# A change to a kernel

A Trainium2 kernel in raw Bass. Each change is traced through the code before it is run; then its result is given, and at the end why.

## The inputs

From the reference program:

~~~python
D_MODEL = 1024
BATCH = 1
SEQ = 512
DEPTH = 1
HEAD_DIM = 64
H_NSA = 4
H_DIL = 6
H_SB = 6
DIL_PAIRS = ((128, 1), (512, 4), (2048, 16))
N_DIL_GROUPS = len(DIL_PAIRS)
H_PER_DIL = H_DIL // N_DIL_GROUPS
CMP_LEN = 32
CMP_STRIDE = 16
CMP_HIDDEN = 128
SEL_BLOCK = 64
SEL_TOPK = 16
WIN_NSA = 512
Q_BLOCK = 128
D_FF = 4 * D_MODEL
N_SOFTMAX_HEADS = H_NSA + H_DIL
RMS_EPS = 1e-6
NEG_INF = -1e30
FORCE_BONUS = 1e4
NSA_Q_W = H_NSA * HEAD_DIM
NSA_KV_W = 6 * HEAD_DIM
NSA_GATE_W = 3 * H_NSA
DIL_W = 3 * H_DIL * HEAD_DIM
SB_W = 3 * H_SB * HEAD_DIM
D_PROJ = NSA_Q_W + NSA_KV_W + NSA_GATE_W + DIL_W + SB_W
PROJ_SPLITS = (NSA_Q_W, NSA_Q_W + NSA_KV_W, NSA_Q_W + NSA_KV_W + NSA_GATE_W,
               NSA_Q_W + NSA_KV_W + NSA_GATE_W + DIL_W)
D_CAT = (H_NSA + H_PER_DIL + H_SB) * HEAD_DIM
DEPTH_2 = 2
CHUNK = 64
N_MIXERS = 2
RWKV_HEAD = 64
RWKV_HEADS = D_MODEL // RWKV_HEAD
DECAY_LORA = 64
AAA_LORA = 64
MV_LORA = 32
GATE_LORA = 160
GN_EPS = 64e-5
CONV_WIDTH = 31
def setup_inputs(seed=0):
    out = dict(first_inputs(seed))
    for name, value in second_inputs(seed + 1).items():
        if name != "x":
            out[name + "_2"] = value
    return out
def setup_inputs(seed=0):
    import zlib
    import numpy as np
    out = dict(_drawn_inputs(seed))
    spreads = {}
    factors = {'norm_mix': 3.493,
     'qk_gain_nsa': 8.0,
     'qk_gain_dil': 8.0,
     'cmp_pe': 2.995,
     'mem_norm_g_2': 8.0,
     'norm_xattn_g_2': 8.0,
     'rwkv_w1_2': 3.434,
     'rwkv_w2_2': 3.43,
     'rwkv_ln_g_2': 3.316,
     'rwkv_ln_b_2': 8.0,
     'conv_b_in_2': 7.59,
     'conv_dw_b_2': 4.285,
     'conv_ln_g_2': 2.875,
     'conv_ln_b_2': 8.0,
     'conv_b_out_2': 5.16}
    for name, (base, spread) in spreads.items():
        noise = np.random.default_rng([zlib.crc32(name.encode()), seed]).standard_normal(out[name].shape)
        drawn = base * np.exp(spread * noise) if base else spread * noise
        out[name] = jnp.asarray(drawn.astype(out[name].dtype))
    for name, factor in factors.items():
        out[name] = (out[name] * factor).astype(out[name].dtype)
    return out
~~~

## The kernel

This version passes the check below. Parts that the changes do not touch are left out, as marked.

~~~python
from contextlib import ExitStack
import numpy as np
import concourse.bass as bass
from concourse import mybir
F32 = mybir.dt.float32
F32R = mybir.dt.float32r
ACT = mybir.ActivationFunctionType
ALU = mybir.AluOpType
AX = mybir.AxisListType
P = 128
T = 512
D = 1024
KD = D // P
# ... lines 14 to 43 left out
CONST_SIZES = [("ident", 128), ("blockones", 128), ("negtri", 128), ("m4", 512), ("cum", 129), ("own", 2 * HEAD_TILES - 2 + 64),
               ("fan_scale", 1), ("fan_bias", 1),
               ("dist", 4 * 512), ("dist_cmp", 4 * 32),
               ("fan", HEAD_TILES * P), ("pick", 4 * HEAD_TILES - 2), ("spread", HEAD_TILES * P)]
CST = {}
_at = 0
for _n, _s in CONST_SIZES:
    CST[_n] = _at
    _at += _s
N_CONST = _at
N_KEEP = CST["dist"]
class Signal:
    def __init__(self, nc, name):
        self.sem = nc.alloc_semaphore(name)
# ... lines 58 to 62 left out
        self.sem, self.base = signal.sem, signal.base
# ... lines 64 to 75 left out
class Core:
    def __init__(self, nc):
# ... lines 78 to 80 left out
        self.chunk = 0
# ... lines 82 to 107 left out
    def cst(self, name, w):
        return self.consts[:, CST[name]:CST[name] + w]
# ... lines 110 to 118 left out
class Start:
    EPS = [1e-6, 64e-6, 64e-5, 1e-5, 1.0]
    def __init__(self, k, a, hs, st):
# ... lines 122 to 124 left out
        self.vecs, self.consts, self.made = k.marks("vecs_landed", "consts_landed", "made")
# ... lines 126 to 129 left out
        self.handed = self.marks[3]
# ... lines 131 to 144 left out
    def scalar(self, act):
# ... lines 146 to 148 left out
        act.dma_start(k.consts[:, :], self.a["consts"][:, 0:N_KEEP]).then_inc(self.consts.sem, 16)
# ... lines 150 to 160 left out
        act.wait_ge(self.consts.sem, self.consts(16))
# ... lines 162 to 194 left out
def open_ring(k, arena, n_chunks):
# ... lines 196 to 199 left out
    k.first, k.limit = k.chunk, k.chunk + n_chunks
# ... lines 201 to 219 left out
class Linear:
    def __init__(self, k, m_tiles, kt, src, act=None, vector=None, pool=None, width=T, feed=None, unroll=False,
# ... lines 222 to 230 left out
        self.marks = k.marks("chunk_used", "bank_free", "weights_hi", "weights_lo", "fed")
# ... lines 232 to 235 left out
        self.chunk, self.c0 = k.chunk, k.chunk - k.first
        self.n_split = min(N, k.limit - k.chunk - AHEAD)
        self.lead = k.lead
        self.n_load = min(N, k.limit - k.chunk - self.lead)
        self.ending = self.n_split < N
        self.raw, self.w, self.slots = k.raw, k.w, k.slots()
        k.chunk += N
# ... lines 243 to 249 left out
        if feed is not None:
            k.advance(kt, "fed")
    def sync(self, sp):
        used, free, hi_r, lo_r, fed = self.marks
        lead = self.lead
        def load(i, j):
# ... lines 256 to 260 left out
            at = self.chunk + j + lead
# ... lines 262 to 270 left out
    def tensor(self, pe):
        k, src, kt, per, width = self.k, self.src, self.kt, self.per, self.width
        used, free, hi_r, lo_r, fed = self.marks
# ... lines 274 to 293 left out
        for i in range(self.n_groups) if by_tile else passes(
# ... lines 295 to 297 left out
            if first_group and self.feed is not None:
                assert per == 1
                for q in range(kt):
                    pe.wait_ge(fed.sem, fed(q + 1))
# ... lines 302 to 350 left out
    def split_hi(self, e, i, n):
        used, free, hi_r, lo_r, fed = self.marks
# ... lines 353 to 357 left out
    def split_lo(self, e, i, n):
        used, free, hi_r, lo_r, fed = self.marks
# ... lines 360 to 363 left out
        used, through = self.marks[0], (m + 1) * self.kt
# ... lines 365 to 380 left out
    def scalar(self, e):
        k, per = self.k, self.per
        used, free, hi_r, lo_r, fed = self.marks
# ... lines 384 to 391 left out
        if self.norm:
# ... lines 393 to 395 left out
            e.activation(k.root[:, :], k.ps[:, 4 - self.bank, :], ACT.Sqrt, scale=1.0 / D, bias=k.bias[1e-6]
# ... lines 397 to 403 left out
    def gpsimd(self, e):
        k, per = self.k, self.per
        used, free, hi_r, lo_r, fed = self.marks
# ... lines 407 to 466 left out
class ClosingTile:
# ... lines 468 to 495 left out
    def sums(self, pe, h):
        product, added, squared, summed, root, inverse, spread = self.closing
# ... lines 498 to 502 left out
    def spreads(self, pe, h):
        k, (product, added, squared, summed, root, inverse, spread) = self.k, self.closing
# ... lines 505 to 507 left out
        mm.then_inc(spread.sem, 1)
# ... lines 509 to 519 left out
    def squares(self, act):
        k, (product, added, squared, summed, root, inverse, spread) = self.k, self.closing
        act.wait_ge(self.last.added.sem, self.last.added(KD - 2))
        for h in range(2):
# ... lines 524 to 526 left out
            act.activation(k.root[:, 2 * h:2 * h + 2], k.ps[:, 4 + 2 * h:6 + 2 * h, 0], ACT.Sqrt, scale=1.0 / D,
# ... lines 528 to 544 left out
    def wait_spread(self, e, h):
        spread = self.closing[6]
        e.wait_ge(spread.sem, spread(h + 1))
# ... lines 548 to 550 left out
def residual(k, kt, src, tmp, per=1, bias=None, squares=True, gain=None, feed=None, early=None, bank=0, ready=None, prev=None,
# ... lines 552 to 610 left out
    stage.handed = lo_r
# ... lines 612 to 621 left out
        self.sp, self.at, self.gw, self.valid = tile("sb_sp", 2, 1280), tile("sb_at", 2, 1280), tile("gates_w", KD, 12), \
# ... lines 623 to 635 left out
        return Linear(self.k, N_PROJ, KD, hs, act=self.in_scalar, vector=self.in_vector, pool=self.in_pool,
                      fill=self.in_tensor, unroll=True, norm=True, ready=ready)
    def wait(self, e, name, n):
        e.wait_ge(self.s[name].sem, self.s[name](n))
    def done(self, ins, name, n=1):
        ins.then_inc(self.s[name].sem, n)
# ... lines 642 to 829 left out
def prepare_mixers(k, a, pr, vt, far, kc, vc):
# ... lines 831 to 833 left out
    tr, te, sq_r, ss_r, rt_r, inv_r, sp_r, nr, picked = k.sig(
        "transposed", "transposed_out", "squared", "heads_summed", "root", "inverse", "spread", "normed", "picks_loaded")
# ... lines 836 to 839 left out
    with k.tile("hn_sq", [P, 4, T], F32) as sq, k.tile("hn_rt", [P, 2, T], F32) as rt, \
# ... lines 841 to 845 left out
        def _(sp):
            c = CST["fan"]
            sp.dma_start(pos[:, :], a["cmp_pe"]).then_inc(placed.sem, 16)
            sp.dma_start(w1[:, :, :], a["cmp_w1"]).then_inc(ld.sem, 16)
            sp.dma_start(far[:, c - N_KEEP:], a["consts"][:, c:CST["pick"]]).then_inc(picked.sem, 16)
            sp.dma_start(w2[:, :], a["cmp_w2"]).then_inc(w2_ld.sem, 16)
            sp.dma_start(far[:, 0:c - N_KEEP], a["consts"][:, N_KEEP:c]).then_inc(k.sig("distances_loaded").sem, 16)
        @block.tensor
        def _(pe):
# ... lines 855 to 861 left out
            for t in range(n):
# ... lines 863 to 865 left out
                c, o = CST["own"] + 2 * HEAD_TILES - 2 - t // 2 * 2, 64 * (t % 2)
                pe.matmul(k.ps[o:o + 64, 0, :], k.consts[:, c:c + 64], sq[:, t % 4, :], start=(t < 2), stop=(t >= n - 2)
# ... lines 868 to 879 left out
            for t in range(n):
# ... lines 881 to 884 left out
                c = CST["fan"] - N_KEEP + t * P
# ... lines 886 to 1191 left out
def first_block(k, a):
    nc = k.nc
    with ExitStack() as outer:
# ... lines 1195 to 1197 left out
        with ExitStack() as mixers:
# ... lines 1199 to 1203 left out
            with ExitStack() as st:
# ... lines 1205 to 1207 left out
                run(k, start, projection.linear(hs, start.handed), projection)
                k.retire(*(f"x{m}_landed" for m in range(KD)))
            far = tile(mixers, "dist", CST["pick"] - N_KEEP)
# ... lines 1211 to 1229 left out
        up_down = mlp(k, room, hid, tmp, w_out.handed, recurrence.load)
# ... lines 1231 to 1255 left out
        stages.append(Linear(k, half, KD, k.ahead, act=act, vector=vector, norm=(n == 0), bank=4, prev=KD,
                             ready=ready if n == 0 else None))
# ... lines 1258 to 1263 left out
class Feed:
    def __init__(self, rec, i, whole, before=None):
        self.k, self.rec, self.i, self.whole, self.before = rec.k, rec, i, whole, before
        self.n = whole.shape[1]
        self.marks = rec.k.marks("mix_based", "mix_made", "fed_hi", "fed")
        self.handed = self.marks[3]
        rec.k.advance(KD, "mix_based", "mix_made", "fed_hi", "fed")
    def base(self, act, m):
        based, made, hi, fed = self.marks
        rec = self.rec
        rec.wait(act, "h_made", m + 1)
        if m >= self.n:
            act.wait_ge(fed.sem, fed(m - self.n + 1))
        act.activation(self.whole[:, m % self.n, :], rec.h[:, m, :], ACT.Copy, scale=rec.keep(self.i, m)).then_inc(based.sem, 1)
    def mix(self, v, m):
        based, made, hi, fed = self.marks
# ... lines 1280 to 1283 left out
    def rounded(self, act, m):
        based, made, hi, fed = self.marks
# ... lines 1286 to 1289 left out
    def rest(self, v, m):
        based, made, hi, fed = self.marks
        v.wait_ge(hi.sem, hi(m + 1))
        v.tensor_tensor(self.rec.xs.lo[:, m, :], self.whole[:, m % self.n, :], as_float(self.rec.xs.hi[:, m, :]), ALU.subtract
                        ).then_inc(fed.sem, 1)
# ... lines 1295 to 1373 left out
            self.feed.mix(v, m)
            if m:
                self.feed.rest(v, m - 1)
        self.feed.rest(v, KD - 1)
class Recurrence:
    C = NB
    MID = 64
    ORDER = (0, 4, 1, 5, 2, 6, 3, 7)
    SOON = 5
    def __init__(self, k, a, low):
        self.k, self.a = k, a
        at = lambda kb: Arena(k, low + 1024 * kb)
        self.xs = at(32).split("xs", KD, T)
        self.h, self.vv = at(64).tile("h", KD, T), at(64).tile("vv", KD, T)
        self.RA, self.decay = at(80).tile("RA", 2, KD, T), at(80).tile("decay", KD, NB, P)
        self.K, self.first = at(112).tile("K", KD, T), at(112).tile("xm_first", KD, T)
        self.rate, self.mixes = at(128).tile("rate", KD, T), at(128).tile("mixes", 6, T)
        s = at(144)
        self.inner_g, self.rt = s.tile("inner_g", 2, T), s.tile("kk_rt", T)
        self.sm, self.omka, self.keeps = s.tile("sm", KD, 12), s.tile("one_minus_ka", KD), s.tile("one_minus_mu", 48)
        self.picks = s.tile("picks", 4 * HEAD_TILES - 2)
        s = at(151)
        self.lora_a = at(151).tile("lora_a", KD, 288)
        self.xm, self.sq, self.wb = s.tile("xm", 4, T), s.tile("sqk", 2, T), s.tile("lora_b", 2, D)
        self.xm_last = at(151).tile("xm_last", 6, T)
        self.inner_w, self.inner_a, self.spread = s.tile("inner_w", T), s.tile("inner_a", T), s.tile("spread", D)
        assert s.at <= k.nc.sbuf_usable_end // 64 * 64
        s = at(163)
        self.E, self.Em, self.t0 = s.tile("E", 2, NB, P + 1), s.tile("Em", 2, NB, P + 1), at(172).tile("t0", T)
        s = at(151)
        self.outer, self.Ta, self.Tb = s.tile("outer", 2, 256), s.tile("Ta", 8, 64), s.tile("Tb", 8, 64)
        self.bonus = s.tile("bonus_rows", T)
        self.q0, self.q1, self.q2, self.q3 = (s.tile(n, 32, 32) for n in ("blocks0", "blocks1", "blocks2", "blocks3"))
        self.Tt = s.tile("Tt", 8, P)
        late = Arena(k, low)
        self.U, self.U64, self.X = late.tile("U", 8, P), late.tile("U64", 8, 64), late.tile("X", NB, P)
        self.M, self.MR = late.tile("M", 8, 3, P), late.tile("MR", 2, 8, P)
        self.AT, self.KT, self.VT, self.BT = late.tile("AT", NB, P), late.tile("KT", NB, P), late.tile("VT", NB, P), \
            late.tile("BT", 2, NB, P)
        self.G = late.tile("G", 2, NB, P)
        self.S, self.Ss, self.Spc, self.SA = late.tile("S", P), late.tile("Ss", 2, P), late.tile("Spc", P), \
            late.tile("SA", 2, P)
        self.wide = late.tile("spread_late", D)
        self.turned = (self.q1, self.q2), (late.tile("blocks4", 32, 32), late.tile("blocks5", 32, 32))
        assert late.at <= low + 64 * 1024
        self.m = {n: k.marks(n) for n in (
            "lora_loaded", "lora_based", "lora_mixed", "mix_used", "lora_inner", "h_made", "constant_made",
            "heads_summed", "kk_root", "kk_inverse", "rate_sums", "rates", "rate_gains",
            "decay_sums", "decays", "key_gained", "bonus_in", "bonus_sums", "bonus_kept", "spread_sums", "bonus_out",
            "cumulated", "grown", "spread", "key_normed", "vec", "small", "early_products", "gathered", "zeroed", "solve",
# ... lines 1424 to 1430 stand in the diff
    def wait(self, e, name, n):
        e.wait_ge(self.m[name].sem, self.m[name](n))
    def done(self, ins, name, n=1):
        ins.then_inc(self.m[name].sem, n)
    def half(self, hh):
        return slice(64 * hh, 64 * hh + 64)
    def chunk(self, i):
        return slice(i * P, (i + 1) * P)
    def keep(self, i, m):
        return self.keeps[:, 8 * i + m:8 * i + m + 1]
    def load(self, e):
        for dst, src in ((self.lora_a[:, :, :], self.a["lora_a"]), (self.wb[0:65, :, :], self.a["lora_b"][0:65, 0:2, :]),
                         (self.picks[:, :], self.a["consts"][:, CST["pick"]:CST["spread"]]),
                         (self.spread[0:2 * KD, :], self.a["consts"][0:2 * KD, CST["spread"]:CST["spread"] + D])):
            self.done(e.dma_start(dst, src), "lora_loaded", 16)
    def build(self, last):
        k = self.k
        used, self.free = k.marks("chunk_used", "bank_free")
        self.feed_k = Feed(self, 2, self.first)
        inputs = MixInputs(self, self.feed_k, last)
        self.k_used, self.k_free = k.marks("chunk_used", "bank_free")
        keys = Linear(k, KD, KD, self.xs, act=self.keys_scalar, vector=self.keys_vector, ready=self.feed_k.handed,
                      fill=self.keys_tensor, release=True, unroll=True)
        self.feed_r = Feed(self, 0, self.xm, keys)
        self.r_used, self.r_free = k.marks("chunk_used", "bank_free")
        queries = Linear(k, KD, KD, self.xs, act=self.queries_scalar, vector=self.queries_vector, pool=self.queries_pool,
                         ready=self.feed_r.handed, fill=self.queries_tensor, release=True, unroll=True, middle=self.queries_middle)
        self.feed_v = Feed(self, 3, self.xm_last, queries)
        self.v_used, self.v_free = k.marks("chunk_used", "bank_free")
        values = Linear(k, KD, KD, self.xs, act=self.values_scalar, vector=self.values_vector, middle=self.values_middle, ready=self.feed_v.handed,
                        fill=self.values_tensor, unroll=True)
# ... lines 1462 to 1468 stand in the diff
            feed.base(act, t - KD + 1 + feed.n)
        if t == KD - 1:
            feed.rounded(act, 0)
            for m in range(1, KD - 1):
                feed.rounded(act, m)
                if m - 1 + feed.n < KD:
                    feed.base(act, m - 1 + feed.n)
    def next_vector(self, v, feed, t):
        if 0 <= t - KD + 1 + feed.n < feed.n:
            feed.mix(v, t - KD + 1 + feed.n)
        if t == KD - 1:
            feed.rest(v, 0)
            for m in range(1, KD):
                feed.rest(v, m)
                if m - 1 + feed.n < KD:
                    feed.mix(v, m - 1 + feed.n)
    def heads_sum(self, pe, m):
        c = HEAD_TILES * 2 - 2 - 2 * m
        pe.wait_ge(self.k_free.sem, self.k_free(m + 1 + RING))
        self.done(pe.matmul(self.k.ps[0:2 * KD, 7, :], self.picks[:, c:c + 2 * KD], self.sq[:, m % 2, :], start=(m == 0),
                            stop=(m == KD - 1)), "heads_summed")
    def keys_tensor(self, pe, t):
        k, wait, done = self.k, self.wait, self.done
        if t == 0:
            wait(pe, "lora_inner", 4)
        else:
            wait(pe, "rates", t)
        done(pe.matmul(k.ps[:, 4, :], self.wb[0:64, 1, t * P:(t + 1) * P], self.inner_a[0:64, :], start=True, stop=True),
             "rate_sums")
        if t:
            wait(pe, "decays", t)
        for i in range(NB):
            mm = pe.matmul(k.ps[:, 5, self.chunk(i)], self.inner_w[0:65, self.chunk(i)], self.wb[0:65, 0, t * P:(t + 1) * P],
                           start=True, stop=True)
        done(mm, "decay_sums")
        if t:
            self.heads_sum(pe, t - 1)
    def keys_scalar(self, act, i, j):
        k, wait, done = self.k, self.wait, self.done
        t = 4 * i + j
        self.next_scalar(act, self.feed_r, t)
        act.wait_ge(self.k_used.sem, self.k_used(t + 1))
        act.activation(self.RA[:, 1, t, :], k.ps[:, j, :], ACT.Copy)
        if t >= 2:
            wait(act, "heads_summed", t - 1)
        act.activation(self.sq[:, t % 2, :], k.ps[:, j, :], ACT.Square, scale=k.vec("k_k", t)).then_inc(self.k_free.sem, 1)
        if t == KD - 1:
            self.feed_r.rounded(act, t)
        if t == 0:
            fed = self.feed_k.handed
            act.wait_ge(fed.sem, fed(KD))
# ... lines 1520 to 1535 left out
    def spread_tensor(self, pe, p):
# ... lines 1537 to 1540 left out
        self.done(pe.matmul(self.k.ps[:, 6, :], self.spread[0:2 * KD, self.chunk(p)], self.rt[0:2 * KD, :], start=True,
                            stop=True), "spread")
    def bonus_tensor(self, pe, p):
        c = HEAD_TILES * 2 - 2 - 2 * p
        self.wait(pe, "bonus_in", p + 1)
        self.done(pe.matmul(self.k.ps[0:2 * KD, 7, :], self.picks[:, c:c + 2 * KD], self.t0[:, :], start=(p == 0),
                            stop=(p == KD - 1)), "bonus_sums")
    def queries_middle(self, pe, t):
        if t == 1:
            self.cumulate(pe, 1)
        if t:
            self.spread_tensor(pe, t - 1)
    def cumulate(self, pe, p):
        k = self.k
        if p:
            self.wait(pe, "grown", 2 * p)
        for i in range(NB):
            mm = pe.matmul(k.ps[:, 4 + i // 2, (i % 2) * (P + 1):(i % 2 + 1) * (P + 1)], self.decay[:, p, i, :],
                           k.cst("cum", P + 1), start=True, stop=True)
        self.done(mm, "cumulated")
    def queries_tensor(self, pe, t):
        if t == 0:
            self.heads_sum(pe, KD - 1)
            self.wait(pe, "rates", KD)
            self.wait(pe, "decays", KD)
            self.cumulate(pe, 0)
        elif t + 1 < KD:
            self.cumulate(pe, t + 1)
        if t == KD - 1:
            self.early_products(pe, 0)
        elif t:
            self.bonus_tensor(pe, t - 1)
    def grow(self, act, p):
        k, wait, done = self.k, self.wait, self.done
        wait(act, "cumulated", p + 1)
        if p >= 2:
            wait(act, "vec", 4 * p - 4)
            wait(act, "small", 3 * p - 3)
        for out, sign in ((self.Em, 1.0), (self.E, -1.0)):
            done(act.activation(out[:, p % 2, :, :].rearrange("p (a b) t -> p a (b t)", a=2), k.ps[:, 4:6, 0:2 * (P + 1)],
                                ACT.Exp, scale=sign * DECAY), "grown")
    def queries_scalar(self, act, i, j):
        k, wait, done = self.k, self.wait, self.done
        t, rows = 4 * i + j, 2 * KD
        if t == 0:
            wait(act, "heads_summed", KD)
            done(act.activation(self.rt[0:rows, :], k.ps[0:rows, 7, :], ACT.Sqrt), "kk_root")
            self.grow(act, 0)
        self.next_scalar(act, self.feed_v, t)
        if t == KD - 1:
            self.feed_v.rounded(act, t)
        else:
            self.grow(act, t + 1)
    def queries_pool(self, g, i, j):
        wait, done = self.wait, self.done
        t = 4 * i + j
        for p in (0, 1) if t == 0 else (t + 1,) if t + 1 < KD else ():
            self.small(g, p)
    def small(self, g, p):
        wait, done = self.wait, self.done
        sm, E, Em = self.sm[:, p, :], self.E[:, p % 2], self.Em[:, p % 2]
        wait(g, "grown", 2 * p + 2)
        done(g.tensor_copy(sm[:, 0:4], Em[:, :, 0]), "small")
        done(g.tensor_copy(sm[:, 8:12], E[:, :, P]), "small")
        done(g.tensor_tensor(sm[:, 4:8], Em[:, :, 0], E[:, :, P], ALU.mult), "small")
    def queries_vector(self, v, i, j):
        t, rows = 4 * i + j, 2 * KD
        if t == 0:
            self.key_gain(v, KD - 1)
            self.wait(v, "kk_root", 1)
            self.done(v.tensor_scalar(self.rt[0:rows, :], self.rt[0:rows, :], 1e-12, None, ALU.max), "kk_inverse")
            self.wait(v, "kk_inverse", 1)
            self.done(v.reciprocal(self.rt[0:rows, :], self.rt[0:rows, :]), "kk_inverse")
        self.next_vector(v, self.feed_v, t)
        if t:
            self.scaled_vectors(v, t - 1)
    def scaled_vectors(self, v, p):
        k, wait, done = self.k, self.wait, self.done
        E, Em, r = self.E[:, p % 2], self.Em[:, p % 2], k.ps[:, p % 4, :]
        cut = lambda t: t.rearrange("p (c t) -> p c t", c=NB)
        R_, A_, K_, B_ = self.RA[:, 0, p, :], self.RA[:, 1, p, :], self.K[:, p, :], self.rate[:, p, :]
        v.wait_ge(self.r_used.sem, self.r_used(p + 1))
        wait(v, "key_gained", p + 1)
        if p:
            wait(v, "bonus_sums", p)
        done(v.scalar_tensor_tensor(self.t0[:, :], r, k.vec("r_k", p), K_, ALU.mult, ALU.mult), "bonus_in")
        wait(v, "spread", p + 1)
        done(v.scalar_tensor_tensor(A_, A_, k.vec("k_k", p), k.ps[:, 6, :], ALU.mult, ALU.mult), "key_normed")
        wait(v, "grown", 2 * p + 2)
        v.tensor_tensor(cut(R_), cut(r), E[:, :, 1:P + 1], ALU.mult).then_inc(self.r_free.sem, 1)
        wait(v, "bonus_in", p + 1)
        done(v.tensor_tensor(cut(K_), cut(K_), Em[:, :, 1:P + 1], ALU.mult), "vec")
        wait(v, "key_normed", p + 1)
        done(v.tensor_tensor(B_, A_, B_, ALU.mult), "vec")
        wait(v, "vec", 4 * p + 2)
        done(v.scalar_tensor_tensor(cut(A_), cut(A_), -1.0, E[:, :, 0:P], ALU.mult, ALU.mult), "vec")
        done(v.tensor_tensor(cut(B_), cut(B_), Em[:, :, 1:P + 1], ALU.mult), "vec")
    def values_middle(self, pe, t):
        if t == 1:
            self.spread_tensor(pe, KD - 1)
        for p in ((), (2,), (), (5,), (7,), (), (), ())[t]:
# ... lines 1642 to 1647 stand in the diff
            self.bonus_tensor(pe, KD - 2 + t)
        if t == 2:
            self.wait(pe, "vec", 4 * KD - 3)
        for p in ((1,), (3,), (4,), (6,), (), (), (), ())[t]:
            self.early_products(pe, p)
    def early_products(self, pe, p):
        k, wait = self.k, self.wait
        if p == 0:
            wait(pe, "grown", 2 * KD)
        else:
            wait(pe, "gathered", 4 * p)
        wait(pe, "vec", 4 * p + 4)
        for q in self.ORDER:
            i, o = q % NB, self.half(q // NB)
            mm = pe.matmul(k.ps[:, 4 + q // NB, self.chunk(i)], self.rate[o, p, self.chunk(i)],
                           self.RA[o, 1, p, self.chunk(i)], start=True, stop=True)
        self.done(mm, "early_products")
    def gather(self, act, p):
        k = self.k
        blocks = self.q0 if p < 4 else self.q3
        at = slice(8 * (p % 4), 8 * (p % 4) + 8)
        self.wait(act, "early_products", p + 1)
        if p == 4:
            self.wait(act, "vec", 4 * KD)
            self.wait(act, "small", 3 * KD)
        for g in range(4):
            s = slice(32 * g, 32 * g + 32)
            self.done(act.activation(blocks[s, :, at].rearrange("p t u -> p u t"),
                                     k.ps[s, 4:6, :].rearrange("p b (u t) -> p (b u) t", u=4)[:, :, s], ACT.Copy),
                      "gathered")
    def values_scalar(self, act, i, j):
        k, wait, done = self.k, self.wait, self.done
        t = 4 * i + j
        if t == 0:
            fed = self.feed_v.handed
            act.wait_ge(fed.sem, fed(KD))
        for p in ((0,), (2,), (), (5,), (7,), (), (), ())[t]:
            self.gather(act, p)
        act.wait_ge(self.v_used.sem, self.v_used(t + 1))
        act.activation(self.vv[:, t, :], k.ps[:, j, :], ACT.Copy).then_inc(self.v_free.sem, 1)
# ... lines 1688 to 1693 stand in the diff
        wait, done = self.wait, self.done
        base = 67 * batch
        blocks, n, x = (self.q0, self.q1, self.q0) if batch == 0 else (self.q3, self.q0, self.q3)
        if batch:
            wait(v, "solve", 67)
        wait(v, "gathered", 16 * batch + 16)
        done(v.transpose(n[:, :, :], blocks[:, :, :]), "solve")
        wait(v, "solve", base + 1)
        done(v.memset(x[:, :, :], 0.0), "solve")
        wait(v, "solve", base + 2)
        done(v.memset(x[:, :, :].rearrange("p a b -> p (a b)")[:, 0:1024:33], 1.0), "solve")
        yield
        for s in range(31):
            rows, cols = 31 - s, s + 1
            tmp = self.outer[:, s % 2, 0:rows * cols].rearrange("p (a b) -> p a b", a=rows)
            wait(v, "solve", base + 3 + 2 * s)
            done(v.tensor_tensor(tmp, n[:, s + 1:32, s].unsqueeze(2).to_broadcast([P, rows, cols]),
                                 x[:, s, 0:cols].unsqueeze(1).to_broadcast([P, rows, cols]), ALU.mult), "solve")
            wait(v, "solve", base + 4 + 2 * s)
            done(v.tensor_tensor(x[:, s + 1:32, 0:cols], x[:, s + 1:32, 0:cols], tmp, ALU.add), "solve")
            if s < 30:
                yield
        wait(v, "solve", base + 65)
        if batch:
            v.wait_ge(self.v_used.sem, self.v_used(KD))
        turned, straight = self.turned[batch]
        done(v.transpose(turned[:, :, :], x[:, :, :]), "solve")
        done(v.transpose(straight[:, :, :], x[:, :, :].rearrange("p t s -> p s t")), "solve")
        yield
    def place(self, g, p):
        wait, done = self.wait, self.done
        wait(g, "solve", 67 * (p // 4) + 67)
        if p:
            wait(g, "sa_seed", p)
            wait(g, "g_sums", p)
        turned, straight = self.turned[p // 4]
        at = slice(8 * (p % 4), 8 * (p % 4) + 8)
        for b in range(4):
            s = slice(32 * b, 32 * b + 32)
            done(g.tensor_copy(self.Tt[s, :, s], turned[s, :, at].rearrange("p t u -> p u t")), "placed")
        for b, (dst, c) in enumerate(((self.Ta, 0), (self.Tb, 32), (self.Ta, 32))):
            s = slice(32 * b, 32 * b + 32)
            done(g.tensor_copy(dst[s, :, c:c + 32], straight[s, :, at].rearrange("p t u -> p u t")), "placed")
        done(g.tensor_copy(self.Tb[0:32, :, 0:32], straight[0:32, :, at].rearrange("p t u -> p u t")), "placed")
    def tokens_tensor(self, pe, p):
        k, wait, done = self.k, self.wait, self.done
        if p == 0:
            wait(pe, "gathered", 4 * KD)
            wait(pe, "bonus_kept", 1)
            pe.wait_ge(self.v_free.sem, self.v_free(KD + RING))
# ... lines 1744 to 1750 left out
        for n, src in enumerate((self.RA[:, 1, p, :], self.rate[:, p, :], self.K[:, p, :], self.vv[:, p, :])):
            for i in range(NB):
                mm = pe.transpose(k.ps[:, 3 + n, self.chunk(i)], src[:, self.chunk(i)], k.ident)
            done(mm, "by_token")
    def tokens_scalar(self, act, p):
        k, wait, done = self.k, self.wait, self.done
# ... lines 1757 to 1770 left out
    def products_tensor(self, pe, p, n):
        k, wait, done = self.k, self.wait, self.done
# ... lines 1773 to 1781 left out
        ra = self.RA[o, :, p, self.chunk(i)]
        pe.matmul(bank[:, 0:256], self.rate[o, p, self.chunk(i)], ra, start=True, stop=True)
        done(pe.matmul(bank[:, 256:512], self.K[o, p, self.chunk(i)], ra, start=True, stop=True), "products")
    def products_vector(self, v, p, n):
        k, wait, done = self.k, self.wait, self.done
# ... lines 1787 to 1791 left out
        if p >= 2 and n == 0:
            wait(v, "y_sums", 4 * (p - 1))
# ... lines 1794 to 1803 left out
        k, wait, done = self.k, self.wait, self.done
# ... lines 1805 to 1815 left out
        k, wait, done = self.k, self.wait, self.done
# ... lines 1817 to 1825 left out
        k, wait, done = self.k, self.wait, self.done
# ... lines 1827 to 1837 left out
        k, wait, done = self.k, self.wait, self.done
# ... lines 1839 to 1845 left out
        k, wait, done = self.k, self.wait, self.done
# ... lines 1847 to 1852 left out
    def g_tensor(self, pe, p):
        k, wait, done = self.k, self.wait, self.done
        wait(pe, "t64_taken", p + 1)
        for q in self.ORDER:
            i, o = q % NB, self.half(q // NB)
            mm = pe.matmul(k.ps[o, 7, self.chunk(i)], self.AT[:, i, o], self.Tt[:, q, :], start=True, stop=True)
        done(mm, "g_sums")
    def seed_kv(self, pe, p):
        k, wait, done = self.k, self.wait, self.done
        if p:
            wait(pe, "state_made", 6 * p)
        wait(pe, "by_token_taken", 4 * p + 4)
        for i in range(NB - 1):
            mm = pe.matmul(k.ps[:, 1, self.chunk(i)], self.KT[:, i, :], self.VT[:, i, :], start=(i == 0), stop=False,
                           skip_group_check=True)
        done(mm, "kv_seed")
    def seed_sa(self, pe, p):
        k, wait, done = self.k, self.wait, self.done
# ... lines 1871 to 1879 left out
    def seed_y(self, pe, p):
        k, wait, done = self.k, self.wait, self.done
        if p:
            wait(pe, "y_taken", p)
        for q in self.ORDER:
            i, o = q % NB, self.half(q // NB)
            mm = pe.matmul(k.ps[o, 2, self.chunk(i)], self.VT[:, i, o], self.M[:, q, 1, :], start=(i == 0), stop=False,
                           skip_group_check=True)
        done(mm, "y_seed")
    def sa_tensor(self, pe, p, i):
        k, wait, done = self.k, self.wait, self.done
        wait(pe, "state_made", 6 * p + 2 * i)
        wait(pe, "g_taken", 4 * p + 4)
        done(pe.matmul(k.ps[:, 0, self.chunk(i)], self.G[:, p % 2, i, :], self.S[:, :], start=False, stop=True,
                       skip_group_check=True), "sa_sums")
    def state_tensor(self, pe, p, i):
        k, wait, done = self.k, self.wait, self.done
        wait(pe, "sa_made", NB * p + i + 1)
        done(pe.matmul(k.ps[:, 1, self.chunk(i)], self.BT[:, p % 2, i, :], self.SA[:, i % 2, :], start=False, stop=True,
                       skip_group_check=True), "state_sums")
    def y_tensor(self, pe, p, i):
        k, wait, done = self.k, self.wait, self.done
        wait(pe, "sa_made", NB * p + i + 1)
        if i:
            wait(pe, "state_scaled", 3 * p + i)
            pe.matmul(k.ps[:, 2, self.chunk(i)], self.Ss[:, i % 2, :], self.RA[:, 0, p, self.chunk(i)], start=False,
                      stop=False, skip_group_check=True)
        for hh in range(2):
            o = self.half(hh)
            mm = pe.matmul(k.ps[o, 2, self.chunk(i)], self.SA[:, i % 2, o], self.MR[:, p % 2, NB * hh + i, :], start=False,
                           stop=True, skip_group_check=True)
        done(mm, "y_sums")
    def state_vector(self, v, p, i):
        k, wait, done = self.k, self.wait, self.done
        sm = self.sm[:, p, :]
        wait(v, "state_sums", 3 * p + i + 1)
        for hh in range(2):
            o = self.half(hh)
            n = k.ps[o, 1, i * P + 64 * hh:i * P + 64 * hh + 64]
            if i == 0:
# ... lines 1920 to 1922 left out
                else:
                    wait(v, "state_zeroed", 1)
# ... lines 1925 to 1930 left out
    def scaled_vector(self, v, p, i):
        wait, done = self.wait, self.done
# ... lines 1933 to 1937 left out
        if n >= 2:
            wait(v, "y_sums", n - 1)
        done(v.tensor_scalar(self.Ss[:, i % 2, :], self.S[:, :], sm[:, i:i + 1], None, ALU.mult), "state_scaled")
    def sa_vector(self, v, p, i):
        k, wait, done = self.k, self.wait, self.done
# ... lines 1943 to 1947 left out
        if n >= 2:
            wait(v, "y_sums", n - 1)
        done(v.tensor_copy(self.SA[:, i % 2, :], k.ps[:, 0, self.chunk(i)]), "sa_made")
    def u32_scalar(self, act, p):
        k, wait, done = self.k, self.wait, self.done
        wait(act, "u32", p + 1)
        wait(act, "zeroed", 4)
        if p:
            wait(act, "t32", p)
        sums = k.ps[:, 6, :].rearrange("p (u t) -> p u t", u=8)
        for r, c in ((32, 0), (96, 32)):
            done(act.activation(self.U[r:r + 32, :, 2 * c:2 * c + 32], sums[r:r + 32, :, c:c + 32], ACT.Copy), "u32_taken")
    def ak_v_scalar(self, act, p):
        k, wait, done = self.k, self.wait, self.done
        wait(act, "ak_v", p + 1)
        if p:
            wait(act, "sa_seed", p)
        done(act.activation(self.X[:, :, :], k.ps[:, 5, :].rearrange("p (c t) -> p c t", c=NB), ACT.Copy), "ak_v_taken")
    def t32_scalar(self, act, p):
        k, wait, done = self.k, self.wait, self.done
        wait(act, "l32", p + 1)
        wait(act, "placed", 8 * p + 8)
        done(act.activation(self.Tb[32:64, :, 0:32], k.ps[32:64, 7, :].rearrange("p (u t) -> p u t", u=8)[:, :, 0:32],
                            ACT.Copy), "l32_taken")
        wait(act, "t32", p + 1)
        for r in (0, 64):
            done(act.activation(self.Tt[r:r + 32, :, r + 32:r + 64].rearrange("p (b u) t -> p b u t", b=2),
                                k.ps[r:r + 32, 3:5, :].rearrange("p b (u t) -> p b u t", u=4)[:, :, :, r + 32:r + 64],
                                ACT.Copy), "t32_taken")
    def u64_scalar(self, act, p):
        k, wait, done = self.k, self.wait, self.done
        wait(act, "u64", p + 1)
        if p:
            wait(act, "t64", p)
        done(act.activation(self.U64[64:128, :, :], k.ps[64:128, 5, :].rearrange("p (u t) -> p u t", u=8), ACT.Copy),
             "u64_taken")
    def t64_scalar(self, act, p):
        k, wait, done = self.k, self.wait, self.done
        wait(act, "t64", p + 1)
        done(act.activation(self.Tt[0:64, :, 64:128], k.ps[0:64, 6, :].rearrange("p (u t) -> p u t", u=8), ACT.Copy),
             "t64_taken")
    def g_scalar(self, act, p):
        k, wait, done = self.k, self.wait, self.done
        wait(act, "g_sums", p + 1)
        if p >= 2:
            wait(act, "sa_sums", 3 * (p - 1))
        for i in range(NB):
            done(act.activation(self.G[:, p % 2, i, :], k.ps[:, 7, self.chunk(i)], ACT.Copy, scale=self.sm[:, p, i:i + 1]),
                 "g_taken")
    def y_scalar(self, act, p):
        k, wait, done = self.k, self.wait, self.done
        wait(act, "y_sums", 4 * p + 4)
        done(act.activation(self.RA[:, 0, p, :], k.ps[:, 2, :], ACT.Copy), "y_taken")
    def spread_late(self, pe, p):
        k, wait, done = self.k, self.wait, self.done
# ... lines 2003 to 2009 stand in the diff
        self.done(v.tensor_tensor(self.vv[:, p, :], self.vv[:, p, :], self.k.ps[:, 3, :], ALU.mult), "bonus_out")
    def tensor(self, pe):
        self.tokens_tensor(pe, 0)
        for q in range(8):
            self.products_tensor(pe, 0, q)
        self.u32_tensor(pe, 0, 0, self.SOON)
        self.ak_v_tensor(pe, 0, 0, self.SOON)
        self.u32_tensor(pe, 0, self.SOON, 8)
        self.ak_v_tensor(pe, 0, self.SOON, 8)
        self.seed_kv(pe, 0)
        self.t32_tensor(pe, 0)
        self.u64_tensor(pe, 0)
        self.spread_late(pe, 0)
        self.t64_tensor(pe, 0)
        self.g_tensor(pe, 0)
        self.seed_sa(pe, 0)
        self.seed_y(pe, 0)
        for p in range(KD):
            n, more = p + 1, p + 1 < KD
            self.state_tensor(pe, p, 0)
            if more:
                self.tokens_tensor(pe, n)
            self.y_tensor(pe, p, 0)
            self.sa_tensor(pe, p, 1)
            if more:
                for q in range(4):
                    self.products_tensor(pe, n, q)
            self.state_tensor(pe, p, 1)
            if more:
                for q in range(4, 8):
                    self.products_tensor(pe, n, q)
            self.sa_tensor(pe, p, 2)
            self.y_tensor(pe, p, 1)
            if more:
                self.u32_tensor(pe, n, 0, self.SOON)
                self.ak_v_tensor(pe, n, 0, self.SOON)
            self.state_tensor(pe, p, 2)
            if more:
                self.u32_tensor(pe, n, self.SOON, 8)
                self.ak_v_tensor(pe, n, self.SOON, 8)
            self.sa_tensor(pe, p, 3)
            if more:
                self.t32_tensor(pe, n)
# ... lines 2053 to 2063 stand in the diff
    def scalar(self, act):
        self.tokens_scalar(act, 0)
        self.u32_scalar(act, 0)
        self.ak_v_scalar(act, 0)
        self.t32_scalar(act, 0)
        self.u64_scalar(act, 0)
        self.t64_scalar(act, 0)
        self.g_scalar(act, 0)
        for p in range(KD):
            n, more = p + 1, p + 1 < KD
            if more:
                self.tokens_scalar(act, n)
                self.u32_scalar(act, n)
                self.ak_v_scalar(act, n)
                self.t32_scalar(act, n)
                self.u64_scalar(act, n)
            self.y_scalar(act, p)
            if more:
                self.t64_scalar(act, n)
                self.g_scalar(act, n)
    def gpsimd(self, g):
        fed = self.feed_v.handed
        g.wait_ge(fed.sem, fed(KD))
        self.wait(g, "key_normed", KD)
        for t in (self.Tt, self.Ta, self.Tb):
            self.done(g.memset(t[:, :, :], 0.0), "zeroed")
        self.wait(g, "zeroed", 3)
        self.place(g, 0)
        g.wait_ge(self.v_used.sem, self.v_used(KD))
        self.wait(g, "placed", 8)
        self.done(g.memset(self.U[:, :, :], 0.0), "zeroed")
        for p in range(KD):
            if p:
                self.place(g, p)
    def vector(self, v):
        self.wait(v, "small", 3 * KD)
        self.wait(v, "vec", 4 * KD)
        for _ in self.solve_steps(v, 0):
            pass
        steps = self.solve_steps(v, 1)
        v.wait_ge(self.v_used.sem, self.v_used(KD))
        self.done(v.memset(self.S[:, :], 0.0), "state_zeroed")
        for q in range(8):
            self.products_vector(v, 0, q)
        for q in range(self.SOON, 8):
            self.queries_vector_mask(v, 0, q)
        self.bonus_vector(v, 0)
        def some(p, count):
            for _ in range(count if p < 3 else 0):
                next(steps, None)
# ... lines 2114 to 2140 left out
class GroupNorm:
    def __init__(self, k, a, recurrence, z, mem, sq, ms, room):
        self.k, self.a, self.z, self.mem, self.sqm, self.ms = k, a, z, mem, sq, ms
        self.y, self.bonus, self.inner = recurrence.RA[:, 0], recurrence.vv, recurrence.inner_g
        self.wb, self.picks = room.tile("gwb", 2, D), room.tile("gpick", -(-(N_CONST - CST["pick"]) // 8) * 8)
# ... lines 2146 to 2148 left out
        self.memory = k.marks("squared", "summed", "root", "inverse", "normed", "fed_hi", "fed")
        self.loaded = k.marks("lora_loaded", "memory_loaded")
        self.splits = k.marks("weights_hi", "weights_lo")
        self.handed, self.fed = self.marks[12], self.memory[6]
# ... lines 2153 to 2155 left out
        k.advance(KD, "gn_mean", "gn_centred", "gn_squared", "gn_summed", "gn_spread", "lora_out", "gn_scaled", "gn_shifted",
                  "gn_done", "z_hi", "z_lo", "squared", "normed", "fed_hi", "fed")
# ... lines 2158 to 2160 left out
    def sync(self, sp):
# ... lines 2162 to 2165 left out
        sp.dma_start(self.picks[:, 0:N_CONST - CST["pick"]], a["consts"][:, CST["pick"]:N_CONST]).then_inc(ld.sem, 16)
# ... lines 2167 to 2180 left out
    def tensor(self, pe):
        k, y, rows = self.k, self.y, 2 * KD
        me, ce, sq, va, rt, iv, sp_r, go, n1, n2, nd, zh, zl = self.marks
        squared, summed, root, inverse, normed, hi, fed = self.memory
# ... lines 2185 to 2189 left out
        def variance(m):
            pe.wait_ge(sq.sem, sq(m + 1))
            c = CST["own"] + HEAD_TILES * 2 - 2 - 2 * m
            pe.matmul(k.ps[0:rows, 2, :], k.consts[:, c:c + rows], self.sqt[:, m % 2, :], start=(m == 0),
# ... lines 2194 to 2206 left out
    def fill(self, pe, t):
# ... lines 2208 to 2213 left out
        if 1 <= t <= KD:
            if t >= 2:
                pe.wait_ge(n1.sem, n1(t - 1))
            c = CST["spread"] - CST["pick"] + (t - 1) * P
            pe.matmul(k.ps[:, 4, :], self.picks[0:rows, c:c + P], self.rtt[0:rows, 1, :], start=True, stop=True
                      ).then_inc(sp_r.sem, 1)
    def scalar(self, act):
        k, y, rows = self.k, self.y, 2 * KD
        me, ce, sq, va, rt, iv, sp_r, go, n1, n2, nd, zh, zl = self.marks
        squared, summed, root, inverse, normed, hi, fed = self.memory
# ... lines 2224 to 2244 left out
        act.activation(k.root[:, 0:MEM], k.ps[:, 4, 0:MEM], ACT.Sqrt, scale=1.0 / D, bias=k.bias[1e-6]).then_inc(root.sem, 1)
# ... lines 2246 to 2266 left out
    def vector(self, v):
        k, y, rows = self.k, self.y, 2 * KD
        me, ce, sq, va, rt, iv, sp_r, go, n1, n2, nd, zh, zl = self.marks
        squared, summed, root, inverse, normed, hi, fed = self.memory
# ... lines 2271 to 2276 left out
        def memory_rest(m):
            v.wait_ge(hi.sem, hi(m + 1))
            v.tensor_tensor(self.ms.lo[:, m, :], self.mem[:, m, :], as_float(self.ms.hi[:, m, :]), ALU.subtract
                            ).then_inc(fed.sem, 1)
# ... lines 2281 to 2289 left out
        def shift(m):
            v.wait_ge(n1.sem, n1(m + 1))
            v.scalar_tensor_tensor(y[:, m, :], y[:, m, :], k.vec("ln_b", m), self.bonus[:, m, :], ALU.add, ALU.add
# ... lines 2293 to 2334 left out
class Attention:
    U = 16
    def __init__(self, k, km, vt, at):
# ... lines 2338 to 2343 left out
        self.handed = self.marks[9]
# ... lines 2345 to 2357 left out
        return Linear(k, KD, KD, k.ahead, vector=vector, act=act, fill=self.tensor_step, norm=True, bank=4, unroll=True,
                      ready=ready, prev=KD)
# ... lines 2360 to 2452 left out
class Conformer:
    PAIR_OPS = 2 * (TAPS - PE_TAPS)
    BOUNDS = (0, 0, 12, 34, 48, 70, 96, 118, 140)
    def __init__(self, k, at, top, ready, prev):
# ... lines 2457 to 2465 left out
        self.norm = k.marks("gn_mean", "gn_centred", "gn_squared", "gn_var", "gn_root", "gn_inverse", "gn_scaled",
                            "gn_shifted", "fed_hi", "fed")
        self.handed = self.norm[9]
# ... lines 2469 to 2475 left out
        k.advance(KD, "gn_centred", "gn_squared", "gn_scaled", "gn_shifted", "fed_hi", "fed")
# ... lines 2477 to 2565 left out
    def memory_vector(self, v, i, j):
# ... lines 2567 to 2569 left out
        me, ce, sq, va, rt, iv, n1, n2, hi, fed = self.norm
        self.taps_vector(v, self.BOUNDS[KD], 4 * self.PAIR_OPS)
        v.wait_ge(me.sem, me(1))
        for m in range(KD):
            v.scalar_tensor_tensor(y[:, m, :], k.ps[:, 0, :], -1.0 / D, y[:, m, :], ALU.mult, ALU.add).then_inc(ce.sem, 1)
# ... lines 2575 to 2577 left out
        def rest(m):
            v.wait_ge(hi.sem, hi(m + 1))
            v.tensor_tensor(self.out.lo[:, m, :], y[:, m, :], as_float(self.out.hi[:, m, :]), ALU.subtract
                            ).then_inc(fed.sem, 1)
# ... lines 2582 to 2588 left out
    def memory_scalar(self, act, i, j):
        k, y, m = self.k, self.y, 4 * i + j
        me, ce, sq, va, rt, iv, n1, n2, hi, fed = self.norm
# ... lines 2592 to 2598 left out
        if m == 14:
            act.wait_ge(va.sem, va(1))
            act.activation(self.rt[:, :], k.ps[:, 1, :], ACT.Sqrt, scale=1.0 / D, bias=k.bias[1e-5]).then_inc(rt.sem, 1)
# ... lines 2602 to 2615 left out
    before = 0
# ... lines 2617 to 2705 left out
def second_block(k, a, recurrence, result):
# ... lines 2707 to 2712 left out
    k.lead, k.first, k.limit = RING + AHEAD, k.chunk, k.n_chunks
# ... lines 2714 to 2717 left out
    ms, km, vt = at(32).split("ms", KD, MEM), at(48).tile("km", KD, MEM), at(56).tile("vt", 2, D)
# ... lines 2719 to 2728 left out
    kv = Linear(k, 2 * KD, KD, ms, act=keys_scalar, width=MEM, ready=gn.fed, fill=gn.fill, unroll=True)
    out = residual(k, KD, z, tmp, gain="xattn0", ready=gn.handed, prev=0, fill=keys.turn, early=keys.turned)
    stages = [gn, kv, out]
    for layer in range(2):
        attention = Attention(k, km, vt, at)
        q = attention.queries(out.handed)
        os_ = residual(k, KD, attention.out, tmp, gain=f"ffn{layer}", ready=attention.handed, prev=KD)
        ffn = conv_ffn(k, layer, at, tmp, os_.handed, gain="mix1" if layer == 0 else None,
# ... lines 2737 to 2740 left out
        conformer = Conformer(k, at, top, ffn[-1].handed, KD)
        again = MemoryKeys(k, km, vt, turned)
        kv = conformer.memory(again, ms)
        out = residual(k, KD, conformer.out, tmp, bias="cb_out", gain="xattn1", ready=conformer.handed, prev=2 * KD,
# ... lines 2745 to 2748 left out
def build(nc, a, out):
# ... lines 2750 to 2754 left out
    k.root = nc.alloc_sbuf_tensor("root", [P, T], F32)
    k.vecs = nc.alloc_sbuf_tensor("vecs", [P, N_VEC], F32)
    k.consts = nc.alloc_sbuf_tensor("consts", [P, N_KEEP], F32)
# ... lines 2758 to 2760 left out
    k.ps = nc.alloc_psum_tensor("ps", [P, 8, 512], F32)
# ... lines 2762 to 2784 left out
def layout(i):
# ... lines 2786 to 2818 left out
    lora_b = np.zeros((4, P, D), lora_a.dtype)
# ... lines 2820 to 2823 left out
    return {
        "x": act(n["x"][0]), "mem": act(n["mem_2"][0]), "wall": wall,
        "vecs": np.ascontiguousarray(np.concatenate([vecs[m] for m, _ in VEC_SIZES], axis=1)),
        "consts": constants(), "valid": (np.arange(P)[:, None] >= 31).astype(np.float32),
# ... lines 2828 to 2834 left out
def constants():
# ... lines 2836 to 2851 left out
    c["spread"] = np.concatenate([(p == 2 * m + q // 64) for m in range(HEAD_TILES)], axis=1)
# ... lines 2853 to 2857 left out
def kernel(**inputs):
# ... lines 2859 to 2869 left out
    return np.ascontiguousarray(y.transpose(2, 1, 0)).reshape(1, T, D)
~~~

## The check

Each version is built for the chip and then run in the instruction-level simulator with its race detector on. The run must end, and the outputs must be finite and agree with the reference within bounds. A version can fail by a data race, a semaphore race, a deadlock, NaN or inf, wrong values, a read of memory that it has not written, or a refusal by the build. The simulator fills memory that was never written with NaN and refuses most reads of bytes that still belong to an earlier tile.

## Change 1, to the kernel above

~~~diff
--- before.py
+++ after.py
@@ -1424,7 +1424,8 @@
             "placed", "by_token", "by_token_taken", "products", "masked", "ak_v", "ak_v_taken", "u32", "u32_taken",
             "t32", "t32_taken", "l32", "l32_taken", "u64", "u64_taken", "t64", "t64_taken", "g_sums", "g_taken",
             "sa_seed", "kv_seed", "y_seed", "sa_sums", "sa_made", "state_sums", "state_made", "state_scaled", "state_kept",
-            "state_zeroed", "y_sums", "y_taken", "spread_loaded")}
+            "state_zeroed", "y_sums", "y_taken", "spread_loaded",
+            "bonus_cleared")}
         k.advance(64, "lora_loaded")
         k.advance(KD, "spread")
         k.advance(4, "zeroed")
@@ -1462,7 +1463,7 @@
         self.stages = inputs, keys, queries, values, self
     def sync(self, sp):
         sp.wait_ge(self.v_used.sem, self.v_used(KD))
-        self.done(sp.dma_start(self.wide[0:2 * KD, :], self.a["consts"][0:2 * KD, CST["spread"]:CST["spread"] + D]),
+        self.done(sp.dma_start(self.wide[:, :], self.a["consts"][:, CST["spread"]:CST["spread"] + D]),
                   "spread_loaded", 16)
     def next_scalar(self, act, feed, t):
         if 0 <= t - KD + 1 + feed.n < feed.n:
@@ -1642,6 +1643,10 @@
             self.early_products(pe, p)
     def values_vector(self, v, i, j):
         if i == 0 and j == 0:
+            fed = self.feed_v.handed
+            v.wait_ge(fed.sem, fed(KD))
+            self.done(v.memset(self.bonus[:, :], 0.0), "bonus_cleared")
+        if i == 0 and j == 0:
             self.scaled_vectors(v, KD - 1)
     def values_tensor(self, pe, t):
         if t < 2:
@@ -1688,6 +1693,7 @@
         for p in ((1,), (3,), (4,), (6,), (), (), (), ())[t]:
             if p == 4:
                 wait(act, "bonus_sums", KD)
+                wait(act, "bonus_cleared", 1)
                 done(act.activation(self.bonus[0:2 * KD, :], k.ps[0:2 * KD, 7, :], ACT.Copy), "bonus_kept")
             self.gather(act, p)
     def solve_steps(self, v, batch):
@@ -2003,7 +2009,7 @@
         wait(pe, "t32_taken", 2 * p + 2)
         wait(pe, "bonus_kept", 1)
         wait(pe, "spread_loaded", 16)
-        done(pe.matmul(k.ps[:, 3, :], self.wide[0:2 * KD, self.chunk(p)], self.bonus[0:2 * KD, :], start=True, stop=True),
+        done(pe.matmul(k.ps[:, 3, :], self.wide[:, self.chunk(p)], self.bonus[:, :], start=True, stop=True),
              "spread_sums")
     def bonus_vector(self, v, p):
         self.wait(v, "spread_sums", p + 1)
@@ -2053,11 +2059,11 @@
             self.y_tensor(pe, p, 2)
             if more:
                 self.u64_tensor(pe, n)
-                self.seed_kv(pe, n)
+                self.spread_late(pe, n)
             self.y_tensor(pe, p, 3)
             if more:
                 self.t64_tensor(pe, n)
-                self.spread_late(pe, n)
+                self.seed_kv(pe, n)
                 self.g_tensor(pe, n)
                 self.seed_sa(pe, n)
                 self.seed_y(pe, n)
~~~

### Trace

1. The hunks in order.
 - Name list: adds `"bonus_cleared"`, one more semaphore.
 - `sync`: the DMA into `wide` goes from rows 0–15 to all 128; `spread_loaded` still rises by 16.
 - `values_vector`: at i=j=0, waits for `fed(KD)`, memsets all of `bonus`, and increments `bonus_cleared`.
 - `values_scalar`: at p==4, adds a wait for `bonus_cleared` 1.
 - `spread_late`: contraction grows from 16 to 128 rows, bank 3.
 - `tensor`: for n≥1, `spread_late` and `seed_kv` (bank 1) swap places around `y_tensor(p, 3)` and `t64_tensor`.

2. Name. `self.m` is built by `k.marks(n)` over the list, so `self.done(..., "bonus_cleared")` resolves. One increment is made and one wait asks for 1. No other printed user of the name exists, so a missing advance shifts no later base. The semaphore total lies in omitted lines and cannot be formed.

3. Are rows 16–127 of `wide` defined and zero? The source is `(p == 2 * m + q // 64) for m in range(HEAD_TILES)`; with eight tiles the largest match is p = 15, so higher rows hold 0. `consts` spans P rows, and `GroupNorm` already DMAs this column range whole. Destination bytes: U 4, U64 2, X 2, M 12, MR 8, AT/KT/VT 6, BT 4, G 4, S group 3 KiB, so `wide` covers low+45 to low+49, inside `xs` (32–64). Its last readers are the values matmuls, and `sp.wait_ge(self.v_used.sem, self.v_used(KD))` stands ahead. PE waits for `spread_loaded` 16; the Trainium skill's DMA page says only the full 16 means all data landed. Defined and ordered.

4. Whose bytes does the memset hit? From 151: `outer` 2 KiB, `Ta` 2, `Tb` 2, so `bonus` is 157–159. That is slot 3 of `xm_last` (151–163) and slot 3 of `xm`; `lora_a` (151–160) is earlier. `sq` begins at 159 and does not overlap. Could `feed_v` still use slot 3? Only m=3 uses it (m % 6). Its users are `base`, `mix`, `rounded` and `rest`; `rest(7)` raises `fed` to KD after waiting for `hi(8)`. Thus `fed(KD)` covers both ScalarE's reads and VectorE's own. Those `rest` calls come at t=7 of `queries_vector`, before `values_vector`, so the wait is satisfiable.

5. Memset against the later copy. ScalarE writes rows 0–15 only after `bonus_cleared` 1, then raises `bonus_kept`. At t=2 it needs `bonus_sums` KD, supplied by `bonus_tensor(6)` and `(7)` at values t=0,1; part 7 needs `scaled_vectors(7)`, issued after the memset, with no back edge. PE's `bonus_kept` wait follows ScalarE's wait, so rows 16–127 are ordered too. Nothing else printed in these stages writes 157–159: the Pool memsets are `Tt`, `Ta`, `Tb` and `U`.

6. Matmul value. 112 extra products are 0·0, so the sum is unchanged and no NaN enters. Operands both start at partition 0, with 512 output columns in one bank.

7. `spread_late(n)` moved earlier: can bank 3 be live? `t32_tensor(n)` writes it, ScalarE reads `ps[r:r+32, 3:5]` twice per part, and the wait is `t32_taken` 2n+2: 4 for n=1, 10 for n=4, 16 for n=7. That covers both reads. `tokens_tensor(n)` had already overwritten bank 3, so `bonus_vector(n-1)` must precede it; its waits are omitted. `t32_scalar(n)` needs l32, t32 and placed, and precedes `y_scalar(p)` on ScalarE, so PE does not wait on itself. Part 0 already issues it after u64 and before t64.

8. `seed_kv(n)` moved later. It waits for `state_made` 6n and `by_token_taken` 4n+4, reads `KT`, `VT`, and clears bank 1 with i=0. Its consumer `state_tensor(n, 0)` still follows on PE. Does the space between depend on `kv_seed`? `y_tensor(p, 3)` needs `sa_made` 4p+4 and `state_scaled` 3p+3, both from part p; `t64_tensor`'s operand comes from `u64_scalar`, before `y_scalar`. VectorE's loop is omitted, but neither printed chain needs `kv_seed` of part n.

9. Can `KT`/`VT` be overwritten under the later seed? `tokens_scalar(n+1)` follows `g_scalar(n)`, which waits for `g_sums` n+1, issued by PE after `seed_kv(n)`. The Trainium skill's TensorE page says matmuls complete in program order, so the reads are done.

10. The riskiest new access is the full-height memset over `xm_last`, closed by `v.wait_ge(fed.sem, fed(KD))`; the swap is closed by the `t32_taken` and `g_sums` waits. Residual doubt is the omitted semaphore count and VectorE order. The forecast is a pass.

Verdict before the run: it passes the check (chance of passing: 86 in 100).

### Result

The version passed the check.

## Why change 1 passed

A near version failed with a data race:

~~~text
RaceCondition: Single-core race (core 0)
WRITE(bonus_rows_68_3664) without proper synchronization with prior op READ(xm_55_3651) which is DVE instruction #521, but this WRITE is only synchronized with DVE instructions through #518.
Prior Instruction I-9681 : DVE TensorTensor wait:S[fed_hi]>=16 out=[dt.float32r@xs_lo_39_3635_set+3584:[[4096, 128], [1, 512]]] in=[dt.float32@xm_55_3651_set+1536:[[2048, 128], [1, 512]], dt.float32@xs_hi_38_3634_set+3584:[[4096, 128], [1, 512]]] op=AluOpType.subtract  update:S[fed]++1
Current Instruction I-9052 :  PL Memset out=[dt.float32@bonus_rows_68_3664_set:[[512, 128], [1, 512]]] mode=Const constant=0  update:S[bonus_cleared]++1
~~~

From that version to this one:

~~~diff
--- before.py
+++ after.py
@@ -1596,6 +1596,4 @@
         wait, done = self.wait, self.done
         t = 4 * i + j
-        if t == 0:
-            done(g.memset(self.bonus[:, :], 0.0), "bonus_cleared")
         for p in (0, 1) if t == 0 else (t + 1,) if t + 1 < KD else ():
             self.small(g, p)
@@ -1645,4 +1643,8 @@
             self.early_products(pe, p)
     def values_vector(self, v, i, j):
+        if i == 0 and j == 0:
+            fed = self.feed_v.handed
+            v.wait_ge(fed.sem, fed(KD))
+            self.done(v.memset(self.bonus[:, :], 0.0), "bonus_cleared")
         if i == 0 and j == 0:
             self.scaled_vectors(v, KD - 1)
~~~

The likeliest break is the new memset of all of `bonus`. By the code, `bonus` starts at 151 + 2 + 2 + 2 = 157 and ends at 159 (KiB above low). That is slot 3 of `xm`, which `feed_r` uses for m = 3 and 7, and slot 3 of `xm_last`, which `feed_v` uses for m = 3.

The near version put the memset in `queries_pool` at t == 0, with no wait for either feed. Its message names the pair: Pool I-9052 writes `bonus_rows` while DVE I-9681 reads `xm` at +1536 and `xs_hi` at +3584. That is slot 3 and m = 7: `rest(v, KD - 1)` of `feed_r`. The memset was ordered only through DVE #518, while the read is #521.

Here the memset sits in `values_vector` on VectorE behind `v.wait_ge(fed.sem, fed(KD))`. Each `Feed` advances the shared `fed` by KD, so `feed_v`'s full count lies above all of `feed_r`'s increments. By `rest`'s wait for `hi`, it also follows ScalarE's rounding. `wait(act, "bonus_cleared", 1)` then orders the 16-row copy, and PE's `bonus_kept` wait orders the read. The rule, that overlapping accesses on different engines, at least one of them a write, need synchronization (here a wait), comes from the message. The simulator pass does not settle the chip.

The trace in hindsight. The forecast was right. Step 4 decided it: it found the overlap at 157–159 and the `fed(KD)` wait. Its gap is that it names slot 3 of `xm` but tests only `feed_v`; `feed_r`'s m = 3 and m = 7 use that slot too, and m = 7 is the near version's pair. The same wait covers them, because `fed` is cumulative. The recounts agree: 45 KiB before `wide`, 112 zero products, `t32_taken` 4, 10 and 16. Step 7 (bank 3 and `bonus_vector`), step 8 (`t64_tensor`'s operand) and step 9 (`tokens_scalar` as the writer of `KT`/`VT`) rest partly on left-out lines. The result settles, for the simulator, the open doubts over the semaphore total and VectorE's order.

To carry over. When a clear is added to a tile laid over ring buffers, compute its byte range, list every feed whose slots fall in it, and check that the clear waits for the last read of the latest feed.
